# A change to a kernel

A Trainium2 kernel in raw Bass. Each change is traced through the code before it is run; then its result is given, and at the end why.

## The inputs

From the reference program:

~~~python
D_MODEL = 1024
BATCH = 1
SEQ = 512
DEPTH = 1
N_HEADS_A = 8
HEAD_DIM = 64
WIDTH_A = N_HEADS_A * HEAD_DIM
IDX_HEADS = 8
IDX_DIM = 64
TOPK_MAX = 256
N_HEADS_B = 8
WIDTH_B = N_HEADS_B * HEAD_DIM
N_BUCKETS = 32
MAX_DISTANCE = 128
PEER_HEADS = 8
N_KEYS = 128
N_EXPERTS = N_KEYS * N_KEYS
PEER_QDIM = 256
PEER_HALF = PEER_QDIM // 2
PEER_TOPK = 16
Q_BLOCK = 128
TOK_CHUNK = 128
EPS = 1e-6
IN_SPLIT_SIZES = (WIDTH_A, WIDTH_A, WIDTH_A,
                  IDX_HEADS * IDX_DIM, IDX_DIM, IDX_HEADS,
                  WIDTH_B, WIDTH_B, WIDTH_B,
                  D_MODEL, D_MODEL)
IN_WIDTH = 3 * WIDTH_A + IDX_HEADS * IDX_DIM + IDX_DIM + IDX_HEADS + 3 * WIDTH_B + 2 * D_MODEL
CHUNK = 64
N_META = 16
D_MIX = D_MODEL
D_ATTN = D_MIX // 2
N_HEADS = D_ATTN // HEAD_DIM
D_POOL = D_MIX - D_ATTN
POOL_WINDOWS = (2, 4, 8, 16)
N_POOL_GROUPS = len(POOL_WINDOWS)
POOL_GROUP_DIM = D_POOL // N_POOL_GROUPS
D_IN = 3 * D_ATTN + N_HEADS + D_POOL
def setup_inputs(seed=0):
    out = dict(first_inputs(seed))
    for name, value in second_inputs(seed + 1).items():
        if name != "x":
            out[name + "_2"] = value
    return out
def setup_inputs(seed=0):
    import zlib
    import numpy as np
    out = dict(_drawn_inputs(seed))
    spreads = {}
    factors = {'b_ada': 5.187,
     'norm1_g': 4.415,
     'norm2_g': 3.623,
     'rel_bias': 3.854,
     'q_norm_w_2': 6.209,
     'k_norm_w_2': 8.0}
    for name, (base, spread) in spreads.items():
        noise = np.random.default_rng([zlib.crc32(name.encode()), seed]).standard_normal(out[name].shape)
        drawn = base * np.exp(spread * noise) if base else spread * noise
        out[name] = __import__('jax').numpy.asarray(drawn.astype(out[name].dtype))
    for name, factor in factors.items():
        out[name] = (out[name] * factor).astype(out[name].dtype)
    return out
~~~

## The kernel

This version passes the check below. Parts that the changes do not touch are left out, as marked.

~~~python
import concourse.bass as bass
from concourse import mybir
from contextlib import ExitStack, contextmanager
P = 128
D = 1024
KT = D // P
T = 512
TT = T // P
META = 16
L2 = META + T
NH, DH = 8, 64
HP = NH // 2
TOPK = 128
BUCKETS = 32
REL = T + P - 1
PH, NK, PK = 8, 128, 16
ADA = 6 * D // P
FF = 2816 // P
EPS = 1e-6
GATED, TAKEN = -1e30, -3e38
SLOTS = 4
HIGHS = 2
G, GS = 2, 4
GROUPS = PK // G
BEST_AFTER = 2
IDX_SCALE = 64 ** -0.5 * 8 ** -0.5
B_ADA, G1, G2, GF, N1, N2, QN, PS, BF = 0, 48, 56, 64, 72, 80, 88, 90, 94
SMALL = 96
S_QK, S_KI, S_WI, S_V, S_GATE = 0, 20, 21, 22, 30
S_PROJ, S_OUT, S_WQ = 46, 54, 62
S_IN2, S_V2, S_FG, S_POOL, S_OUT2, S_UP, S_DOWN = 78, 90, 94, 95, 96, 104, 148
TILES = 172
V_QK, V_KI, V_WI, V_PROJ, V_OUT, V_IN2, V_V2, V_POOL, V_OUT2, V_UP = 0, 20, 21, 22, 30, 38, 50, 52, 53, 61
A_V, A_GATE, A_WQ = 0, 4, 20
SQ0, MS = [0, 8, 16, 24, 40], [0, 1, 2, 3, 12]
class Signal:
    CREDIT = 4
    def __init__(self, sem):
        self.sem = sem
    def ready(self, n):
        return n + 1 + self.CREDIT
    def free(self, n, depth):
        return n + 1 + self.CREDIT - depth
class Steps:
    def __init__(self, eng, sem):
        self.eng, self.sem, self.n, self.shift = eng, sem, 0, 0
    def __call__(self, instruction):
        instruction.then_inc(self.sem, 1)
        self.n += 1
    def wait(self):
        self.eng.wait_ge(self.sem, self.shift + self.n)
    @contextmanager
    def loop(self, count, per):
        with self.eng.Fori(0, count) as i:
            base, shift = self.n, self.shift
            self.shift = shift + i * per
            yield i
            assert self.n - base == per, (self.n - base, per)
        self.n, self.shift = base + per * count, shift
def program(nc, xT, metaT, cond, w_ada, small, onehot, rel_bias, w_stream, sub_keys, experts, outT):
    f32, u32, f32r = mybir.dt.float32, mybir.dt.uint32, mybir.dt.float32r
    ALU, ACT, AX = mybir.AluOpType, mybir.ActivationFunctionType, mybir.AxisListType.X
    rel_dram = nc.dram_tensor("rel_rows", (NH, REL + 1), f32, kind="Internal").ap()
    ctx = ExitStack()
    with ctx:
        def sb(name, shape, dtype=f32):
            return ctx.enter_context(nc.sbuf_tensor(name, shape, dtype))
        place = {}
        def sb_placed(name, shape, dtype=f32):
            place[name] = -(-nc.sbuf_base // 32) * 32
            return sb(name, shape, dtype)
        def over(name, shape, other, dtype=f32r, start=0):
            return nc.alloc_sbuf_tensor_at(name, shape, dtype, offset=place[other] + 4 * start)
        def sem(name):
            return ctx.enter_context(nc.semaphore(name))
# ... lines 76 to 86 left out
        ident = sb("ident", [P, P])
# ... lines 88 to 98 left out
        ARENA = 31100
        arena = sb_placed("arena", [P, ARENA])
        used = [0]
        def take(*shape):
            n = 1
            for s in shape:
                n *= s
            a = arena[:, used[0]:used[0] + n]
            used[0] += n
            assert used[0] <= ARENA, used[0]
            if len(shape) == 2:
                a = a.rearrange("p (a b) -> p a b", b=shape[1])
            if len(shape) == 3:
                a = a.rearrange("p (a b c) -> p a b c", b=shape[1], c=shape[2])
            return a
        def take_rounded(name, *shape):
            a = over(name, [P, *shape], "arena", start=used[0])
            take(*shape)
            return a
        qk = take(20, T)
        QI, KA, QA, KB, QB = 0, 4, 8, 12, 16
# ... lines 120 to 126 left out
        probT = [take(TT, P) for _ in range(2)]
        stage = [take(T) for _ in range(2)]
        stage_v = take(TT, P)
# ... lines 130 to 133 left out
        logit = [sq[:, c, 0:T] for c in range(2)]
# ... lines 135 to 198 left out
        stage2 = [take(L2) for _ in range(2)]
        stage2_v = take(TT + 1, P)
        logit2 = [take(L2) for _ in range(2)]
        probT2 = [take(TT + 1, P) for _ in range(2)]
# ... lines 203 to 213 left out
        psum = ctx.enter_context(nc.psum_tensor("psum", [P, 8 * 512], f32))
        def bank(b, width=512, start=0):
            return psum[:, b * 512 + start:b * 512 + start + width]
        def seam(b, width=L2):
            return psum[:, (b + 1) * 512 - META:(b + 1) * 512 - META + width]
        zs_all = [bank(2), bank(3, 384), bank(4, 256), bank(3, 128, 384)]
# ... lines 220 to 230 left out
        def signal(engine, name):
            s = Signal(sem(name))
            signals[engine].append(s)
            return s
# ... lines 235 to 254 left out
        s_done = signal("pe", "s_done")
        s_taken = signal("dve", "s_taken")
        exp_done = signal("act", "exp_done")
        p_done = signal("dve", "p_done")
        t_done = signal("pe", "t_done")
        t_taken = signal("act", "t_taken")
        pv_done = signal("pe", "pv_done")
        y_taken = signal("dve", "y_taken")
# ... lines 263 to 300 left out
        def start(eng, name):
            for s in signals[name]:
                eng.sem_inc(s.sem, Signal.CREDIT)
        def tell(eng, steps, s):
            steps.wait()
            eng.sem_inc(s.sem, 1)
# ... lines 307 to 310 left out
            def ada_load(j, n0, q=0, per=0):
                if n0 >= SLOTS:
                    eng.wait_ge(ada_used.sem, ada_used.free(n0 + q * per, SLOTS))
                eng.dma_start(ada[:, j, :], w_ada[n0 + q * per]).then_inc(ada_ready[j], 16)
            def refill(q, j):
                eng.wait_ge(tile_done.sem, tile_done.ready(q * SLOTS + j))
                eng.dma_start(ring[:, j, :], w_stream[(q + 1) * SLOTS + j]).then_inc(ring_ready[j], 16)
# ... lines 318 to 347 left out
        def _(pe):
            mm = nc.tensor.matmul
            start(pe, "pe")
            def tile(t0, j, q=0, per=0):
                n = t0 + j
                pe.wait_ge(w_split.sem, w_split.ready(n + q * per))
                return (w_high[:, n % HIGHS, :].rearrange("p (k m) -> p k m", m=P),
                        ring_low[:, n % SLOTS, :].rearrange("p (k m) -> p k m", m=P))
            def part(a, *index):
                return tuple(half[index] for half in a)
            def product(out, a, b, start, stop):
                mm(out, a[0], b[0], start=start, stop=False)
                mm(out, a[0], b[1], start=False, stop=False)
                return mm(out, a[1], b[0], start=False, stop=stop)
            def norm(c, with_meta):
                for k in range(KT):
                    pe.wait_ge(sq_ready.sem, sq_ready.ready(SQ0[c] + k))
                    if k == 0 and c:
                        pe.wait_ge(ms_ready.sem, ms_ready.ready(MS[c] - 1))
                    if with_meta:
                        mm(seam(2, META), ones[:], sq[:, k % 2, 0:META], start=k == 0, stop=k == KT - 1)
                    mm(bank(3), ones[:], sq[:, k % 2, META:], start=k == 0, stop=k == KT - 1)\
                        .then_inc(sq_used.sem, 1)
            def dense(out, w, rhs):
                for k in range(KT):
                    last = product(out, part(w, ALL, k), part(rhs, ALL, k), k == 0, k == KT - 1)
                return last
            def by_token(out, w, tokens):
                for k in range(KT):
                    last = product(out, part(hn_parts, ALL, k, tokens), part(w, ALL, k), k == 0, k == KT - 1)
                return last
            def tile_pair(t0, high, q=0, per=0):
                pe.wait_ge(w_split.sem, w_split.ready(t0 + 1 + q * per))
                low = ring_low[:, t0 % SLOTS:t0 % SLOTS + 2, :]
                return tuple(a.rearrange("p c (k m) -> p k c m", m=P) for a in (high[:], low))
            def pair_by_token(b, w):
                for i in range(TT):
                    last = by_token(bank(b + i // 2, 2 * P, i % 2 * 2 * P), w, slice(META + i * P, META + (i + 1) * P))
                last.then_inc(tile_done.sem, 2)
            ALL = slice(None)
# ... lines 388 to 390 left out
            for a in range(2):
                w = min(512, REL - a * 512)
                last = mm(bank(4 + a, w)[0:NH, :], rel_sb[:], onehot_sb[:, a * 512:a * 512 + w], start=True, stop=True)
            last.then_inc(rel_done.sem, 1)
            norm(0, False)
            rhs = part(hn_parts, ALL, ALL, slice(META, L2))
            pe.wait_ge(hn_ready.sem, hn_ready.ready(0))
            with pe.Fori(0, 5) as q:
# ... lines 399 to 406 left out
            pe.wait_ge(dense_dve.sem, dense_dve.free(V_WI, 2))
            w = part(w, ALL, ALL, slice(0, NH))
            for i in range(TT):
                last = by_token(bank(1, NH, i * NH), w, slice(META + i * P, META + (i + 1) * P))
            last.then_inc(tile_done.sem, 1)
            pe.wait_ge(dense_dve.sem, dense_dve.ready(V_KI))
            n = 0
            for i in range(1, TT):
                for h in range(NH):
                    pe.wait_ge(relu_done.sem, relu_done.free(n, 2))
                    r = slice(64 * (h % 2), 64 * (h % 2) + 64)
                    mm(bank(4 + n % 2, P * (i + 1)), qk[r, QI + h // 2, i * P:(i + 1) * P],
                       ki[r, 0:P * (i + 1)], start=True, stop=True).then_inc(idx_done.sem, 1)
                    n += 1
            pe.wait_ge(dense_dve.sem, dense_dve.ready(V_WI))
            with pe.Fori(0, 2) as q:
                for c, high in enumerate((w_high, v_high)):
                    w = tile_pair(S_V + 2 * c, high, q, 4)
                    pe.wait_ge(dense_act.sem, dense_act.free(A_V + q * 2 + c, 2))
                    pair_by_token(2 * c, w)
            units = [(e, i) for e in range(2) for i in range(TT)]
            U = len(units)
            pe.wait_ge(relu_done.sem, relu_done.ready(23))
            with pe.Fori(0, HP) as q:
                pe.wait_ge(staged.sem, staged.ready(q))
                for u in range(U + 1):
                    if u < U:
                        e, i = units[u]
                        r = slice(64 * e, 64 * e + 64)
                        pe.wait_ge(s_taken.sem, s_taken.free(q * U + u, 2))
                        mm(bank(2 + u % 2, P * (i + 1)), stage[0][r, i * P:(i + 1) * P],
                           stage[1][r, 0:P * (i + 1)], start=True, stop=True).then_inc(s_done.sem, 1)
                    if u % 2 == 1:
                        w = tile(S_GATE, u // 2, q, 4)
                        pe.wait_ge(dense_act.sem, dense_act.free(A_GATE + q * 4 + u // 2, 2))
                        dense(bank(u // 2 % 2), w, rhs).then_inc(tile_done.sem, 1)
                    if u >= 1:
                        w = u - 1
                        e, i = units[w]
                        pe.wait_ge(p_done.sem, p_done.ready(q * U + w))
                        pe.wait_ge(t_taken.sem, t_taken.free(q * U + w, 2))
                        for j in range(i + 1):
                            last = nc.tensor.transpose(bank(4 + w % 2, P, j * P),
                                                       logit[w % 2][:, j * P:(j + 1) * P], ident[:])
                        last.then_inc(t_done.sem, 1)
                        if w == 0:
                            pe.wait_ge(y_taken.sem, y_taken.free(q, 1))
                        pe.wait_ge(t_taken.sem, t_taken.ready(q * U + w))
                        for j in range(i + 1):
                            last = mm(bank(6, P, i * P)[64 * e:64 * e + 64, :], stage_v[:, j, 64 * e:64 * e + 64],
                                      probT[w % 2][:, j, :], start=j == 0, stop=j == i)
                        last.then_inc(pv_done.sem, 1)
            pe.wait_ge(y_taken.sem, y_taken.ready(HP - 1))
            with pe.Fori(0, HP) as q:
                pe.wait_ge(staged.sem, staged.ready(HP + q))
                for e in range(2):
                    pe.wait_ge(sp_done.sem, sp_done.free((q * 2 + e) * TT, 1))
                    for i in reversed(range(TT)):
                        mm(zs_all[i], stage[0][:, i * P:(i + 1) * P], stage_h[e][:, i * P:T],
                           start=True, stop=True).then_inc(z_done.sem, 1)
                    for n, i in enumerate(reversed(range(TT))):
                        item = (q * 2 + e) * TT + n
                        pe.wait_ge(sp_gated.sem, sp_gated.ready(item))
                        pe.wait_ge(a_done.sem, a_done.free(item, 2))
                        mm(us_all[n][:, 0:T - i * P], stage[0][:, i * P:(i + 1) * P], stage_h[e][:, i * P:T],
                           start=True, stop=False)
                        mm(us_all[n][:, 0:P], ident[:], strict[:], start=False, stop=False)
                        for j in range(i, TT):
                            last = mm(us_all[n][:, (j - i) * P:T - i * P], neg_tri[:] if j == i else neg_ones[:],
                                      sp[j], start=False, stop=j == TT - 1)
                        last.then_inc(u_done.sem, 1)
                    pe.wait_ge(a_done.sem, a_done.ready((q * 2 + e) * TT + TT - 1))
                    if e == 0:
                        pe.wait_ge(yb_taken.sem, yb_taken.free(q, 1))
                    for i in range(TT):
                        last = mm(bank(6, T - i * P, i * P)[64 * e:64 * e + 64, :],
                                  stage_v[:, i, 64 * e:64 * e + 64], az[i], start=i == 0, stop=i == TT - 1)
                    last.then_inc(yb_done.sem, 1)
            pe.wait_ge(yb_taken.sem, yb_taken.ready(HP - 1))
            pe.wait_ge(dense_act.sem, dense_act.ready(A_WQ - 1))
            with pe.Fori(0, 2) as q:
                for j in range(4):
                    w = tile(S_PROJ, j, q, 4)
                    pe.wait_ge(dense_dve.sem, dense_dve.free(V_PROJ + q * 4 + j, 2))
                    for e in range(2):
                        for k in range(HP):
                            last = product(bank(2 * (j % 2) + e), part(w, ALL, HP * e + k),
                                           (y_high[e][:, k, :], y_low[:, HP * e + k, :]), k == 0, k == HP - 1)
                    last.then_inc(tile_done.sem, 1)
            pe.wait_ge(dense_dve.sem, dense_dve.ready(V_OUT - 1))
# ... lines 497 to 523 left out
            def v_rows(n, g, first, last_one):
                s = g % GS
                pe.wait_ge(diag_done.sem, diag_done.ready(n + g))
                for c in range(G):
                    for a in range(2):
                        last = mm(bank(2 + a), diag[:, s, c * P:(c + 1) * P], rows[:, s, c, D + a * 512:D + (a + 1) * 512],
                                  start=first and c == 0, stop=last_one and c == G - 1)
                last.then_inc(rows_used.sem, 1)
            with pe.Fori(0, TT) as n:
# ... lines 533 to 544 left out
                last.then_inc(f_done.sem, 1)
            norm(2, False)
            norm(3, True)
            pe.wait_ge(hn_ready.sem, hn_ready.ready(2))
            meta = part(hn_parts, ALL, ALL, slice(0, META))
            with pe.Fori(0, 3) as q:
                for j in range(4):
                    w = tile(S_IN2, j, q, 4)
                    pe.wait_ge(dense_dve.sem, dense_dve.free(V_IN2 + q * 4 + j, 2))
                    dense(seam(4 + 2 * (j % 2), META), w, meta)
                    dense(bank(5 + 2 * (j % 2)), w, rhs).then_inc(tile_done.sem, 1)
            pe.wait_ge(dense_dve.sem, dense_dve.ready(V_V2 - 1))
            for c, high in enumerate((w_high, v2_high)):
                w = tile_pair(S_V2 + 2 * c, high)
                by_token(bank(4 + c, 2 * P)[0:META, :], w, slice(0, META))
                pair_by_token(2 * c, w)
            w = tile(S_FG, 0)
            w = part(w, ALL, ALL, slice(0, NH))
            dense(seam(6, META)[0:NH, :], w, meta)
            last = dense(bank(7)[0:NH, :], w, rhs)
            last.then_inc(tile_done.sem, 1)
            pe.wait_ge(dense_dve.sem, dense_dve.ready(V_POOL - 1))
            for n in range(8):
                pe.wait_ge(sq_ready.sem, sq_ready.ready(4 * KT + n))
                pe.wait_ge(ms_ready.sem, ms_ready.ready(3 + n))
                mm(seam(2, META), half_ones[:], sq[:, n % 2, 0:META], start=True, stop=True)
                mm(bank(3), half_ones[:], sq[:, n % 2, META:], start=True, stop=True).then_inc(sq_used.sem, 1)
            pe.wait_ge(cum_done.sem, cum_done.ready(0))
            for i in range(TT):
                last = nc.tensor.transpose(bank(0, NH, i * NH), cum[0:NH, META + i * P:META + (i + 1) * P],
                                           ident[0:NH, 0:NH])
            last.then_inc(cumt_done.sem, 1)
            pe.wait_ge(ms_ready.sem, ms_ready.ready(11))
            for h in range(NH):
                pe.wait_ge(cumr_taken.sem, cumr_taken.free(h, 1))
                mm(seam(4, META), cum_pick[h], cum[0:NH, 0:META], start=True, stop=True)
                mm(bank(5), cum_pick[h], cum[0:NH, META:], start=True, stop=True).then_inc(cumr_done.sem, 1)
            pe.wait_ge(cumr_taken.sem, cumr_taken.ready(NH - 1))
            with pe.Fori(0, HP) as q:
                pe.wait_ge(staged.sem, staged.ready(2 * HP + q))
                for u in range(U + 1):
                    if u < U:
                        e, i = units[u]
                        r = slice(64 * e, 64 * e + 64)
                        pe.wait_ge(s_taken.sem, s_taken.free(HP * U + q * U + u, 2))
                        lhsT = stage2[0][r, META + i * P:META + (i + 1) * P]
                        mm(seam(2 + 2 * (u % 2), META), lhsT, stage2[1][r, 0:META], start=True, stop=True)
                        mm(bank(3 + 2 * (u % 2), P * (i + 1)), lhsT, stage2[1][r, META:META + P * (i + 1)],
                           start=True, stop=True).then_inc(s_done.sem, 1)
                    if u >= 1:
                        w = u - 1
                        e, i = units[w]
                        item = HP * U + q * U + w
                        pe.wait_ge(p_done.sem, p_done.ready(item))
                        pe.wait_ge(t_taken.sem, t_taken.free(item, 2))
                        nc.tensor.transpose(bank(0, P, (w % 2) * P), logit2[w % 2][:, 0:P], ident[:])
                        for j in range(i + 1):
                            last = nc.tensor.transpose(bank(6 + w % 2, P, j * P),
                                                       logit2[w % 2][:, META + j * P:META + (j + 1) * P], ident[:])
                        last.then_inc(t_done.sem, 1)
                        if w == 0:
                            pe.wait_ge(y_taken.sem, y_taken.free(HP + q, 1))
                        pe.wait_ge(t_taken.sem, t_taken.ready(item))
                        out = bank(1, P, i * P)[64 * e:64 * e + 64, :]
                        mm(out, stage2_v[:, TT, 64 * e:64 * e + 64], probT2[w % 2][:, TT, :],
                           start=True, stop=False)
                        for j in range(i + 1):
                            last = mm(out, stage2_v[:, j, 64 * e:64 * e + 64],
                                      probT2[w % 2][:, j, :], start=False, stop=j == i)
                        last.then_inc(pv_done.sem, 1)
            w = tile(S_POOL, 0)
            pe.wait_ge(pooled_done.sem, pooled_done.ready(0))
            pe.wait_ge(y_taken.sem, y_taken.ready(2 * HP - 1))
            for g in range(4):
                last = product(bank(2 + g), part(w, ALL, g), (pooled_high[:, g, :], pooled_low[:, g, :]), True, True)
            last.then_inc(tile_done.sem, 1)
            pe.wait_ge(dense_dve.sem, dense_dve.ready(V_POOL))
            with pe.Fori(0, 2) as q:
                for j in range(4):
                    w = tile(S_OUT2, j, q, 4)
                    pe.wait_ge(dense_dve.sem, dense_dve.free(V_OUT2 + q * 4 + j, 2))
                    dense(bank(j % 2), w, (mix_high, mix_low)).then_inc(tile_done.sem, 1)
            norm(4, False)
            pe.wait_ge(hn_ready.sem, hn_ready.ready(3))
            with pe.Fori(0, FF // 2) as q:
                for j in range(4):
                    w = tile(S_UP, j, q, 4)
                    if j % 2 == 0:
                        pe.wait_ge(dense_dve.sem, dense_dve.free(V_UP + q * 2 + j // 2, 2))
                    dense(bank(j), w, rhs).then_inc(tile_done.sem, 1)
            pe.wait_ge(dense_dve.sem, dense_dve.ready(V_UP + FF - 1))
# ... lines 636 to 646 left out
        def _(act):
# ... lines 648 to 650 left out
            def hold():
                act.sem_inc(held["act"], 1)
# ... lines 653 to 657 left out
            def high_parts(c, first, shift=None):
                for k in range(KT):
                    act.wait_ge(normed.sem, normed.ready(c * KT + k))
                    if shift is None:
                        ins = op(hn_high[:, k, first:], hn[:, k, first:], ACT.Copy)
                    else:
                        ins = op(hn_high[:, k, first:], hn[:, k, first:], ACT.Identity, bias=shift[:, k:k + 1])
                    ins.then_inc(high_ready.sem, 1)
            def norm(c, first):
                for k in range(KT):
                    act.wait_ge(sq_used.sem, sq_used.free(SQ0[c] + k, 2))
                    op(sq[:, k % 2, first:], x[:, k, first:], ACT.Square).then_inc(sq_ready.sem, 1)
                act.wait_ge(ms_ready.sem, ms_ready.ready(MS[c]))
                op(rstd[:, first:], rstd[:, first:], ACT.Sqrt).then_inc(root_ready.sem, 1)
# ... lines 672 to 683 left out
            with act.Fori(0, 2) as q:
                for c in range(2):
                    act.wait_ge(tile_done.sem, tile_done.ready(S_V + q * 4 + 2 * c + 1))
                    hold()
                    op(v[:, :, bass.ds((q * 2 + c) * 2 * P, 2 * P)],
                       bank(2 * c, 1024).rearrange("p (a b) -> p a b", b=2 * P), ACT.Copy).then_inc(dense_act.sem, 1)
            units = [(e, i) for e in range(2) for i in range(TT)]
            U = len(units)
            def gate(q, j):
                act.wait_ge(tile_done.sem, tile_done.ready(S_GATE + q * 4 + j))
                hold()
                op(gates[:, q * 4 + j, :], bank(j % 2), ACT.Copy).then_inc(dense_act.sem, 1)
            def softmax_pair(base, lg, width, copy, between=None):
                for u in range(U + 1):
                    if u < U:
                        w = width(units[u][1])
                        act.wait_ge(s_taken.sem, s_taken.ready(base + u))
                        op(lg[u % 2][:, 0:w], lg[u % 2][:, 0:w], ACT.Exp, bias=col[:, 2 + u % 2:3 + u % 2],
                           accum_out=col[:, 4 + u % 2:5 + u % 2]).then_inc(exp_done.sem, 1)
                    if between and u % 2 == 1:
                        between(u // 2)
                    if u >= 1:
                        act.wait_ge(t_done.sem, t_done.ready(base + u - 1))
                        act.wait_ge(pv_done.sem, pv_done.free(base + u - 1, 2))
                        copy(u - 1, units[u - 1][1])
            def copy_a(u, i):
                op(probT[u % 2][:, 0:i + 1, :], bank(4 + u % 2, P * (i + 1)).rearrange("p (a b) -> p a b", b=P),
                   ACT.Copy).then_inc(t_taken.sem, 1)
            with act.Fori(0, HP) as q:
                softmax_pair(q * U, logit, lambda i: P * (i + 1), copy_a, lambda j: gate(q, j))
            with steps.loop(HP, 16) as q:
                for e in range(2):
                    act.wait_ge(yb_done.sem, yb_done.free(q * 2 + e, 1))
                    item = (q * 2 + e) * TT
                    act.wait_ge(z_done.sem, z_done.ready(item + TT - 1))
                    for i in reversed(range(TT)):
                        steps(op(az[i], zs_all[i], ACT.Abs))
# ... lines 721 to 726 left out
                    for n, i in enumerate(reversed(range(TT))):
                        act.wait_ge(u_done.sem, u_done.ready(item + n))
                        op(az[i], us_all[n][:, 0:T - i * P], ACT.Exp).then_inc(a_done.sem, 1)
            for m in (0, 8, 4, 12):
# ... lines 731 to 734 left out
            def best_weights(n):
                act.wait_ge(best_done.sem, best_done.ready(n))
                op(best[:], best[:], ACT.Exp, bias=col[:, 8:9], accum_out=col[:, 9:10])\
                    .then_inc(best_exp.sem, 1)
            def query(n, j):
                act.wait_ge(tile_done.sem, tile_done.ready(S_WQ + n + j))
                act.wait_ge(key_done.sem, key_done.free(n + j, 2))
                op(qh[j % 2][:], bank(j % 2), ACT.Copy).then_inc(dense_act.sem, 1)
                act.wait_ge(key_done.sem, key_done.ready(n + j))
                hold()
                scores = sc[:, :, j, :] if isinstance(n, int) else sc[:, :, bass.ds(n + j, 1), :]
                src = bank(2 + j % 2).rearrange("p (a b) -> p a b", b=P)
                op(scores, src if isinstance(n, int) else src.unsqueeze(2), ACT.Copy).then_inc(key_taken.sem, 1)
            def token_rows(n):
                act.wait_ge(htok_done.sem, htok_done.ready(n))
                op(h_tok[:, n, :], psum[:, (4 + 2 * (n % 2)) * 512:(6 + 2 * (n % 2)) * 512], ACT.Copy)\
                    .then_inc(htok_taken.sem, 1)
# ... lines 752 to 761 left out
            def diagonals(n, g):
                s = g % GS
                act.wait_ge(coef_done.sem, coef_done.ready(n + g))
                for c in range(G):
                    ins = op(diag[:, s, c * P:(c + 1) * P], ident[:], ACT.Copy, scale=coef[:, s, c:c + 1])
                    if c == G - 1:
                        steps.wait()
                        ins.then_inc(diag_done.sem, 1)
                    else:
                        steps(ins)
            def gelus(n, best_n=None):
                for g in range(GROUPS):
                    act.wait_ge(pre_done.sem, pre_done.ready(n + g))
                    op(pre[:, g % GS, :], pre[:, g % GS, :], ACT.Gelu).then_inc(gelu_done.sem, 1)
                    diagonals(n, g)
                    if g == BEST_AFTER and best_n is not None:
                        best_weights(best_n)
            def sum_out(j):
                act.wait_ge(rows_used.sem, rows_used.ready(j * (PH * GROUPS) + (PH * GROUPS - 1)))
                act.wait_ge(f_done.sem, f_done.free(j, 1))
                op(acc[:], psum[:, 2 * 512:4 * 512], ACT.Copy).then_inc(acc_done.sem, 1)
            with steps.loop(TT - 1, PH * GROUPS * (G - 1)) as j:
                with steps.loop(PH, GROUPS * (G - 1)) as h:
# ... lines 785 to 789 left out
            sum_out(TT - 1)
            act.wait_ge(x_ready.sem, x_ready.ready(1))
            norm(2, META)
            act.wait_ge(x_ready.sem, x_ready.ready(2))
            act.wait_ge(meta_loaded, 16)
            norm(3, 0)
            high_parts(2, 0)
            for n in range(8):
                act.wait_ge(dense_dve.sem, dense_dve.ready(V_IN2 + n))
                act.wait_ge(sq_used.sem, sq_used.free(4 * KT + n, 2))
                op(sq[:, n % 2, :], big[:, n, :], ACT.Square).then_inc(sq_ready.sem, 1)
                act.wait_ge(ms_ready.sem, ms_ready.ready(4 + n))
                op(rstd[:], rstd[:], ACT.Sqrt).then_inc(root_ready.sem, 1)
            act.wait_ge(fg_done.sem, fg_done.ready(0))
            steps(op(lf2[0:NH, :], lf2[0:NH, :], ACT.Exp, scale=-1.0))
            steps.wait()
            op(lf2[0:NH, :], lf2[0:NH, :], ACT.Ln, bias=1.0).then_inc(fg_exp.sem, 1)
            for h in range(NH):
                act.wait_ge(cumr_done.sem, cumr_done.ready(h))
                op(cum_row[:, h, :], seam(4), ACT.Copy, scale=-1.0).then_inc(cumr_taken.sem, 1)
            def copy_2(u, i):
                steps(op(probT2[u % 2][:, TT, :], bank(0, P, (u % 2) * P), ACT.Copy))
                steps(op(probT2[u % 2][:, 0:i + 1, :],
                         bank(6 + u % 2, P * (i + 1)).rearrange("p (a b) -> p a b", b=P), ACT.Copy))
                steps.wait()
                act.sem_inc(t_taken.sem, 1)
            with steps.loop(HP, 2 * U) as q:
                softmax_pair(HP * U + q * U, logit2, lambda i: META + P * (i + 1), copy_2)
            act.wait_ge(x_ready.sem, x_ready.ready(3))
            norm(4, META)
            high_parts(3, META)
            with act.Fori(0, FF // 2) as q:
                for j in range(2):
                    act.wait_ge(tile_done.sem, tile_done.ready(S_UP + q * 4 + 2 * j))
                    act.wait_ge(dense_dve.sem, dense_dve.free(V_UP + q * 2 + j, 2))
                    op(silu[j][:], bank(2 * j), ACT.Silu).then_inc(up_silu.sem, 1)
        @block.gpsimd
        def _(pool):
            start(pool, "pool")
            steps = Steps(pool, own["pool"])
            select = nc.gpsimd.affine_select
            for a, value in ((ident, 0.0), (ones, 1.0), (neg_ones, -1.0), (neg_tri, -1.0),
                             (half_ones, 0.0), (causal, 0.0), (strict, 0.0)):
                steps(nc.gpsimd.memset(a[:], value))
            steps(nc.gpsimd.iota(iota16[:], pattern=[[1, PK]], base=0, channel_multiplier=0,
                                 allow_small_or_imprecise_dtypes=True))
            steps.wait()
            steps(select(out=ident[:], in_=ident[:], compare_op=ALU.not_equal, fill=1.0, base=0,
                         pattern=[[-1, P]], channel_multiplier=1))
            steps(select(out=neg_tri[:], in_=neg_tri[:], compare_op=ALU.is_ge, fill=0.0, base=0,
# ... lines 840 to 844 left out
            steps.wait()
            steps(nc.gpsimd.tensor_tensor(ident_r[:], ident[:], ones[:], ALU.mult))
            for e in range(2):
                steps.wait()
# ... lines 849 to 864 left out
            def split(first, last):
                with steps.loop((last - first) // SLOTS, 2 * SLOTS) as q:
                    for j in range(SLOTS):
                        split_tile(first + j, q, SLOTS)
            def split_pairs(first, rounds, second_high):
                pool.wait_ge(tile_done.sem, tile_done.ready(first - 1))
                with steps.loop(rounds, 2 * SLOTS) as q:
                    for j in range(SLOTS):
                        split_tile(first + j, q, SLOTS, second_high[:, j - 2, :] if j >= 2 else None, SLOTS)
                for n in range(first + rounds * SLOTS, first + rounds * SLOTS + 2):
                    split_tile(n, depth=SLOTS)
# ... lines 876 to 885 left out
            split(S_GATE + 2, 48)
            pool.wait_ge(y_taken.sem, y_taken.ready(HP - 1))
            for e in range(2):
                steps.wait()
                steps(nc.gpsimd.memset(stage_h[e][64 * (1 - e):64 * (1 - e) + 64, :], 0.0))
            tell(pool, steps, half_zeroed)
            with pool.Fori(0, HP) as q:
                for e in range(2):
                    for n, i in enumerate(reversed(range(TT))):
# ... lines 895 to 897 left out
                        select(out=d, in_=d, compare_op=ALU.is_gt, fill=0.0, base=0, pattern=[[1, P]],
                               channel_multiplier=-1).then_inc(sp_gated.sem, 1)
            pool.wait_ge(yb_taken.sem, yb_taken.ready(HP - 1))
            nc.gpsimd.dma_start(keys[:], sub_keys).then_inc(keys_loaded, 16)
            split(48, 80)
            def gathers(n, h):
                for g in range(GROUPS):
                    s = g % GS
                    pool.wait_ge(rows_used.sem, rows_used.free(n + g, GS))
                    pool.sem_inc(held["pool"], 1)
                    steps(nc.gpsimd.tensor_copy(eslot[:, s, :], eidx[:, 0, bass.ds(h * PK + g * G, G)]))
                    steps.wait()
                    pool.sem_inc(held["pool"], 1)
                    for c in range(G):
                        nc.gpsimd.indirect_dma_start(
                            rows[:, s, c, :], None, experts,
                            bass.IndirectOffsetOnAxis(ap=eslot[:, s, c:c + 1], axis=0)).then_inc(rows_ready[s], 16)
# ... lines 915 to 925 left out
        def _(dve):
            V = nc.vector
            start(dve, "dve")
            steps = Steps(dve, own["dve"])
            def hold():
                dve.sem_inc(held["dve"], 1)
            def sync():
                steps.wait()
                hold()
            def stt(out, a, s, b, op0, op1):
                return V.scalar_tensor_tensor(out=out, in0=a, scalar=s, in1=b, op0=op0, op1=op1)
            def ttr(out, a, b, op0, op1, accum):
                return V.tensor_tensor_reduce(out=out, in0=a, in1=b, scale=1.0,
                                              scalar=0.0 if op1 == ALU.add else TAKEN,
                                              op0=op0, op1=op1, accum_out=accum)
            def ada_tiles(q, js, n0, per=SLOTS):
                for j in js:
                    dve.wait_ge(ada_ready[j], 16 * (n0 // SLOTS + 1) + q * (16 * per // SLOTS))
                    sync()
                    steps(ttr(junk_ada, ada[:, j, :],
                              cvec[:], ALU.mult, ALU.add, col[:, j:j + 1]))
                    steps.wait()
                    dve.sem_inc(ada_used.sem, 1)
            def ada_store(q, n0, per=SLOTS):
                sync()
                steps(V.tensor_tensor(mod[:, bass.ds(q * per + n0, SLOTS)], col[:, 0:SLOTS],
                                      vec[:, bass.ds(q * per + (B_ADA + n0), SLOTS)], ALU.add))
# ... lines 953 to 987 left out
            def low_part(low, raw, high):
                steps(V.tensor_copy(high, raw))
                steps.wait()
                steps(V.tensor_tensor(low, raw, high.bitcast(f32), ALU.subtract))
            norm(0, META, gain1, 0, mod[:, 0:KT])
            def qk_out(q, j):
                dve.wait_ge(tile_done.sem, tile_done.ready(S_QK + q * 4 + j))
                steps(V.tensor_scalar(qk[:, q * 4 + j, :], bank(j % 2), 1.0, None, ALU.mult))
                tell(dve, steps, dense_dve)
# ... lines 997 to 1038 left out
            U = len(units)
            def finish_unit(base, u, lg, w):
                dve.wait_ge(exp_done.sem, exp_done.ready(base + u))
                steps(V.reciprocal(col[:, 6 + u % 2:7 + u % 2], col[:, 4 + u % 2:5 + u % 2]))
                steps.wait()
                steps(V.tensor_scalar(lg[u % 2][:, 0:w], lg[u % 2][:, 0:w], col[:, 6 + u % 2:7 + u % 2],
                                      None, ALU.mult))
                tell(dve, steps, p_done)
# ... lines 1047 to 1049 left out
            with steps.loop(HP, 3 + 5 * U + 2) as q:
                dve.wait_ge(s_done.sem, s_done.free(q * U, 1))
                dve.wait_ge(pv_done.sem, pv_done.free(q * U, 1))
                hold()
                steps(V.tensor_copy(stage[0], qk[:, q + QA, :]))
# ... lines 1055 to 1057 left out
                for u in range(U + 1):
                    if u < U:
                        e, i = units[u]
                        w = P * (i + 1)
                        lg = logit[u % 2][:, 0:w]
                        dve.wait_ge(s_done.sem, s_done.ready(q * U + u))
                        dve.wait_ge(t_done.sem, t_done.free(q * U + u, 2))
                        hold()
                        steps(stt(lg, bank(2 + u % 2, w), 0.125, bias[:, q * 2 + e, T - w:T], ALU.mult, ALU.add))
# ... lines 1067 to 1071 left out
                    if u >= 1:
                        finish_unit(q * U, u - 1, logit, P * (units[u - 1][1] + 1))
                dve.wait_ge(pv_done.sem, pv_done.ready(q * U + U - 1))
                hold()
                low_part(y_low[:, q, :], bank(6), y_high[0][:, q, :])
                tell(dve, steps, y_taken)
            dve.wait_ge(half_zeroed.sem, half_zeroed.ready(0))
            with steps.loop(HP, 4 + 2 * TT + 2) as q:
# ... lines 1080 to 1086 left out
                for e in range(2):
                    item = (q * 2 + e) * TT
                    dve.wait_ge(u_done.sem, u_done.free(item, 1))
                    for n, i in enumerate(reversed(range(TT))):
                        dve.wait_ge(soft_done.sem, soft_done.ready(item + n))
                        steps(stt(sp[i], zs_all[i], 0.0, az[i], ALU.max, ALU.add))
                        tell(dve, steps, sp_done)
# ... lines 1094 to 1119 left out
            def bc(a, dims, axis):
                return a.unsqueeze(axis).to_broadcast(dims)
# ... lines 1122 to 1180 left out
            CHOOSE = 1 + 2 + 4 + 2 + 3 + 2 + 3 + 1 + 1 + 2 + 1 + 6 + 1 + 1 + 1
            junks = [hn[:].rearrange("p a b -> p (a b)")[:, c * D:(c + 1) * D] for c in range(G)]
            def dots(n, slot_count, g):
                s = g % GS
                dve.wait_ge(rows_ready[s], slot_count)
                sync()
                for c in range(G):
                    steps(ttr(junks[c], rows[:, s, c, 0:D], h_cur[:], ALU.mult, ALU.add, pre[:, s, c:c + 1]))
                tell(dve, steps, pre_done)
            def weights(n, h, g):
                s = g % GS
                dve.wait_ge(gelu_done.sem, gelu_done.ready(n))
                hold()
                steps(V.tensor_tensor(coef[:, s, :], pre[:, s, :], wgt[:, 0, bass.ds(h * PK + g * G, G)], ALU.mult))
                tell(dve, steps, coef_done)
            GROUP = G + 1
            def experts_of_head(j, h, also_next):
                base = j * (PH * GROUPS) + h * GROUPS
                parts = choose(j + 1, h, j * PH + h + PH) if also_next else iter(())
                for g in range(GROUPS):
                    dots(base + g, j * (PH * GROUPS // GS * 16 * G) + h * (GROUPS // GS * 16 * G)
                         + (g // GS + 1) * 16 * G, g)
                    weights(base + g, h, g)
                    next(parts, None)
            def begin_tile(j):
                sync()
                steps(V.tensor_copy(eidx[:, 0, :], eidx[:, 1, :]))
                steps(V.tensor_copy(wgt[:, 0, :], wgt[:, 1, :]))
                steps(V.tensor_copy(h_cur[:], h_tok[:, j, :]))
                tell(dve, steps, idx_ready)
            def tile_of_tokens(j, also_next):
                with steps.loop(PH, GROUPS * GROUP + (CHOOSE if also_next else 0)) as h:
                    experts_of_head(j, h, also_next)
                if also_next:
                    begin_tile(j + 1)
                dve.wait_ge(f_done.sem, f_done.ready(j))
                hold()
                for k in range(KT):
                    xs = x[:, k, bass.ds(j * P + META, P)]
                    steps(stt(xs, bank(4, P, k * P), mod[:, 40 + k:41 + k], xs, ALU.mult, ALU.add))
# ... lines 1221 to 1287 left out
            with steps.loop(HP, 3 + 5 * U + 2) as q:
                base = q * U + HP * U
                dve.wait_ge(s_done.sem, s_done.free(base, 1))
                dve.wait_ge(pv_done.sem, pv_done.free(base, 1))
                hold()
                steps(V.tensor_copy(stage2[0], big[:, q, :]))
# ... lines 1294 to 1296 left out
                for u in range(U + 1):
                    if u < U:
                        e, i = units[u]
                        w = META + P * (i + 1)
                        lg = logit2[u % 2][:, 0:w]
                        dve.wait_ge(s_done.sem, s_done.ready(base + u))
                        dve.wait_ge(t_done.sem, t_done.free(base + u, 2))
                        hold()
                        steps(stt(lg, seam(2 + 2 * (u % 2), w), cum_tok[:, i, bass.ds(q * 2 + e, 1)],
# ... lines 1306 to 1311 left out
                    if u >= 1:
                        finish_unit(base, u - 1, logit2, META + P * (units[u - 1][1] + 1))
                dve.wait_ge(pv_done.sem, pv_done.ready(base + U - 1))
                hold()
                low_part(mix_low[:, q, :], bank(1), mix_high[:, q, :])
# ... lines 1317 to 1344 left out
def tiles(w):
    k, m = w.shape
    return w.reshape(k // P, P, m // P, P).transpose(2, 1, 0, 3).reshape(m // P, P, k)
def columns(vector):
    return vector.reshape(-1, P).T
def kernel(**inputs):
# ... lines 1351 to 1360 left out
    both = np.concatenate([a["w_proj_a"][0], a["w_proj_b"][0]], axis=0)
# ... lines 1362 to 1368 left out
        tiles(pad(wi, P)), tiles(np.concatenate([va, vb, ga, gb], axis=1)), tiles(both),
# ... lines 1370 to 1379 left out
        np.zeros((P, 1), w_in.dtype)], axis=1)
# ... lines 1381 to 1394 left out
    args = [nc.dram_tensor(n, v.shape, mybir.dt.from_np(v.dtype), kind="ExternalInput").ap()
            for n, v in arrays.items()]
    out = nc.dram_tensor("outT", (D, T), mybir.dt.float32, kind="ExternalOutput").ap()
# ... lines 1398 to 1401 left out
~~~

## The check

Each version is built for the chip and then run in the instruction-level simulator with its race detector on. The run must end, and the outputs must be finite and agree with the reference within bounds. A version can fail by a data race, a semaphore race, a deadlock, NaN or inf, wrong values, a read of memory that it has not written, or a refusal by the build. The simulator fills memory that was never written with NaN and refuses most reads of bytes that still belong to an earlier tile. The race detector takes semaphore waits and drains, with what follows from them, as order. Queue order serves between TensorE's matmuls and transposes, except in the row-tile case below; on another engine it does not order a compute instruction's write after an earlier compute instruction's read, whatever the distance. It also counts as data races, when nothing orders them, two engines on one PSUM bank and 32-partition quadrant, reads included; two matmuls from different row tiles of one tiling mode into one bank and quadrant; and two Pool instructions in which different Q7 cores both read or both write the same 16 partitions, the cores being counted from each operand's start partition. A wait on an engine's compute instruction covers its earlier compute instructions. Most reads of SBUF or PSUM bytes last written under another tensor's name are refused, padding included.

## Change 1, to the kernel above

~~~diff
--- before.py
+++ after.py
@@ -429,33 +429,40 @@
             pe.wait_ge(relu_done.sem, relu_done.ready(23))
             with pe.Fori(0, HP) as q:
                 pe.wait_ge(staged.sem, staged.ready(q))
-                for u in range(U + 1):
-                    if u < U:
-                        e, i = units[u]
-                        r = slice(64 * e, 64 * e + 64)
-                        pe.wait_ge(s_taken.sem, s_taken.free(q * U + u, 2))
-                        mm(bank(2 + u % 2, P * (i + 1)), stage[0][r, i * P:(i + 1) * P],
-                           stage[1][r, 0:P * (i + 1)], start=True, stop=True).then_inc(s_done.sem, 1)
-                    if u % 2 == 1:
+                def scores(u):
+                    e, i = units[u]
+                    r = slice(64 * e, 64 * e + 64)
+                    pe.wait_ge(s_taken.sem, s_taken.free(q * U + u, 2))
+                    mm(bank(2 + u % 2, P * (i + 1)), stage[0][r, i * P:(i + 1) * P],
+                       stage[1][r, 0:P * (i + 1)], start=True, stop=True).then_inc(s_done.sem, 1)
+                def transposes(u):
+                    pe.wait_ge(p_done.sem, p_done.ready(q * U + u))
+                    pe.wait_ge(t_taken.sem, t_taken.free(q * U + u, 2))
+                    for j in range(units[u][1] + 1):
+                        last = nc.tensor.transpose(bank(4 + u % 2, P, j * P),
+                                                   logit[u % 2][:, j * P:(j + 1) * P], ident[:])
+                    last.then_inc(t_done.sem, 1)
+                def values(u):
+                    e, i = units[u]
+                    if u == 0:
+                        pe.wait_ge(y_taken.sem, y_taken.free(q, 1))
+                    pe.wait_ge(t_taken.sem, t_taken.ready(q * U + u))
+                    for j in range(i + 1):
+                        last = mm(bank(6, P, i * P)[64 * e:64 * e + 64, :], stage_v[:, j, 64 * e:64 * e + 64],
+                                  probT[u % 2][:, j, :], start=j == 0, stop=j == i)
+                    last.then_inc(pv_done.sem, 1)
+                scores(0)
+                for u in range(U + 2):
+                    if u + 1 < U:
+                        scores(u + 1)
+                    if u % 2 == 1 and u < U:
                         w = tile(S_GATE, u // 2, q, 4)
                         pe.wait_ge(dense_act.sem, dense_act.free(A_GATE + q * 4 + u // 2, 2))
                         dense(bank(u // 2 % 2), w, rhs).then_inc(tile_done.sem, 1)
-                    if u >= 1:
-                        w = u - 1
-                        e, i = units[w]
-                        pe.wait_ge(p_done.sem, p_done.ready(q * U + w))
-                        pe.wait_ge(t_taken.sem, t_taken.free(q * U + w, 2))
-                        for j in range(i + 1):
-                            last = nc.tensor.transpose(bank(4 + w % 2, P, j * P),
-                                                       logit[w % 2][:, j * P:(j + 1) * P], ident[:])
-                        last.then_inc(t_done.sem, 1)
-                        if w == 0:
-                            pe.wait_ge(y_taken.sem, y_taken.free(q, 1))
-                        pe.wait_ge(t_taken.sem, t_taken.ready(q * U + w))
-                        for j in range(i + 1):
-                            last = mm(bank(6, P, i * P)[64 * e:64 * e + 64, :], stage_v[:, j, 64 * e:64 * e + 64],
-                                      probT[w % 2][:, j, :], start=j == 0, stop=j == i)
-                        last.then_inc(pv_done.sem, 1)
+                    if 1 <= u <= U:
+                        transposes(u - 1)
+                    if u >= 2:
+                        values(u - 2)
             pe.wait_ge(y_taken.sem, y_taken.ready(HP - 1))
             with pe.Fori(0, HP) as q:
                 pe.wait_ge(staged.sem, staged.ready(HP + q))
@@ -582,36 +589,43 @@
             pe.wait_ge(cumr_taken.sem, cumr_taken.ready(NH - 1))
             with pe.Fori(0, HP) as q:
                 pe.wait_ge(staged.sem, staged.ready(2 * HP + q))
-                for u in range(U + 1):
-                    if u < U:
-                        e, i = units[u]
-                        r = slice(64 * e, 64 * e + 64)
-                        pe.wait_ge(s_taken.sem, s_taken.free(HP * U + q * U + u, 2))
-                        lhsT = stage2[0][r, META + i * P:META + (i + 1) * P]
-                        mm(seam(2 + 2 * (u % 2), META), lhsT, stage2[1][r, 0:META], start=True, stop=True)
-                        mm(bank(3 + 2 * (u % 2), P * (i + 1)), lhsT, stage2[1][r, META:META + P * (i + 1)],
-                           start=True, stop=True).then_inc(s_done.sem, 1)
-                    if u >= 1:
-                        w = u - 1
-                        e, i = units[w]
-                        item = HP * U + q * U + w
-                        pe.wait_ge(p_done.sem, p_done.ready(item))
-                        pe.wait_ge(t_taken.sem, t_taken.free(item, 2))
-                        nc.tensor.transpose(bank(0, P, (w % 2) * P), logit2[w % 2][:, 0:P], ident[:])
-                        for j in range(i + 1):
-                            last = nc.tensor.transpose(bank(6 + w % 2, P, j * P),
-                                                       logit2[w % 2][:, META + j * P:META + (j + 1) * P], ident[:])
-                        last.then_inc(t_done.sem, 1)
-                        if w == 0:
-                            pe.wait_ge(y_taken.sem, y_taken.free(HP + q, 1))
-                        pe.wait_ge(t_taken.sem, t_taken.ready(item))
-                        out = bank(1, P, i * P)[64 * e:64 * e + 64, :]
-                        mm(out, stage2_v[:, TT, 64 * e:64 * e + 64], probT2[w % 2][:, TT, :],
-                           start=True, stop=False)
-                        for j in range(i + 1):
-                            last = mm(out, stage2_v[:, j, 64 * e:64 * e + 64],
-                                      probT2[w % 2][:, j, :], start=False, stop=j == i)
-                        last.then_inc(pv_done.sem, 1)
+                def scores(u):
+                    e, i = units[u]
+                    r = slice(64 * e, 64 * e + 64)
+                    pe.wait_ge(s_taken.sem, s_taken.free(HP * U + q * U + u, 2))
+                    lhsT = stage2[0][r, META + i * P:META + (i + 1) * P]
+                    mm(seam(2 + 2 * (u % 2), META), lhsT, stage2[1][r, 0:META], start=True, stop=True)
+                    mm(bank(3 + 2 * (u % 2), P * (i + 1)), lhsT, stage2[1][r, META:META + P * (i + 1)],
+                       start=True, stop=True).then_inc(s_done.sem, 1)
+                def transposes(u):
+                    item = HP * U + q * U + u
+                    pe.wait_ge(p_done.sem, p_done.ready(item))
+                    pe.wait_ge(t_taken.sem, t_taken.free(item, 2))
+                    nc.tensor.transpose(bank(0, P, (u % 2) * P), logit2[u % 2][:, 0:P], ident[:])
+                    for j in range(units[u][1] + 1):
+                        last = nc.tensor.transpose(bank(6 + u % 2, P, j * P),
+                                                   logit2[u % 2][:, META + j * P:META + (j + 1) * P], ident[:])
+                    last.then_inc(t_done.sem, 1)
+                def values(u):
+                    e, i = units[u]
+                    if u == 0:
+                        pe.wait_ge(y_taken.sem, y_taken.free(HP + q, 1))
+                    pe.wait_ge(t_taken.sem, t_taken.ready(HP * U + q * U + u))
+                    out = bank(1, P, i * P)[64 * e:64 * e + 64, :]
+                    mm(out, stage2_v[:, TT, 64 * e:64 * e + 64], probT2[u % 2][:, TT, :],
+                       start=True, stop=False)
+                    for j in range(i + 1):
+                        last = mm(out, stage2_v[:, j, 64 * e:64 * e + 64],
+                                  probT2[u % 2][:, j, :], start=False, stop=j == i)
+                    last.then_inc(pv_done.sem, 1)
+                scores(0)
+                for u in range(U + 2):
+                    if u + 1 < U:
+                        scores(u + 1)
+                    if 1 <= u <= U:
+                        transposes(u - 1)
+                    if u >= 2:
+                        values(u - 2)
             w = tile(S_POOL, 0)
             pe.wait_ge(pooled_done.sem, pooled_done.ready(0))
             pe.wait_ge(y_taken.sem, y_taken.ready(2 * HP - 1))
~~~

### Trace

1. The diff, hunk by hunk.
- Hunk 1, first attention: the loop body becomes `scores`, `transposes` and `values`. `scores(0)` is hoisted, the loop runs to `U + 2`, and `values` trails by one more trip. It touches banks 2/3 (scores), 4/5 (transposes), 6 (values), 0/1 (gates), `stage`, `stage_v`, `logit`, `probT`, and semaphores `s_taken`, `s_done`, `p_done`, `t_taken`, `t_done`, `y_taken`, `pv_done`, `dense_act`, `tile_done`.
- Hunk 2, second attention: the same reordering. It touches banks 2..5 (scores by `seam`), bank 0 at columns 0 or 128 plus banks 6/7 (transposes), bank 1 (values), `stage2`, `stage2_v`, `logit2`, `probT2`, and the same semaphores without the gate.

2. Order on TensorE, hunk 1, with U = 8 (2 heads, 4 blocks).
- Before the loop: S0.
- u=0: S1.
- u=1: S2, gate 0, T0.
- u=2: S3, T1, V0.
- u=3: S4, gate 1, T2, V1.
- u=7: gate 3, T6, V5.
- u=8: T7, V6.
- u=9: V7.

The guard `u % 2 == 1 and u < U` stops a gate at u=9, so gates are still 0..3. Scores, transposes and values run eight times each, in unit order, so every count still matches.

3. Does hunk 1 deadlock? `scores(u+1)` waits `s_taken.free(..., 2)`, which is unit u-1 taken. VectorE takes u-1 after `s_done.ready(u-1)` and `t_done.free(u-1, 2)`, which is T(u-3), issued two trips earlier.
- T(u-1) waits `p_done.ready(u-1)`. That comes from `finish_unit` after VectorE's unit u, which needs S(u) from the trip before and T(u-2), also from the trip before. It also needs exp(u-1).
- ScalarE reaches exp(u-1) after copy(u-3), which needs T(u-3) and V(u-5), both issued. A gate met on the way is from trip u-2 or earlier.
- V(u-2) waits copy(u-2). ScalarE does this after exp(u-1), with `t_done.ready(u-2)` from trip u-1 and `pv_done.free(u-2, 2)`, which is V(u-4) from trip u-2.

With numbers, at u=2: S3 needs unit 1 taken, T1 needs p_done 1, which needs S2 and T0, and V0 needs copy 0. Every edge points backwards. No cycle on the printed lines.

4. Gate placement: `dense_act.free(A_GATE + q * 4 + u // 2, 2)` waits two gates back, which ScalarE empties in `between(u // 2)`. Tile order is unchanged. The weight-splitting lines are partly left out, but their order of consumption is not altered.

5. Are hunk 1's buffers still protected with values one trip later?
- Bank 4 + u%2: T(u) waits `t_taken.free(..., 2)`, so copy(u-2) has finished reading. copy(u-1) reads the other bank: T1 writes bank 5 while copy 0 reads bank 4, which are separate banks.
- `probT[u % 2]`: ScalarE waits `pv_done.free(base + u - 1, 2)` before each copy, so it cannot overwrite what V(u-2) reads.
- `logit[u % 2]`: VectorE's `t_done.free(q * U + u, 2)` orders the overwrite after T(u-2).
- Bank 2 + u%2: S(u) waits s_taken of u-2. This also separates S2 (rows 0..63) from S4 (rows 64..127) in bank 2.
- Bank 6: values groups still run whole, one after another, so no `start` falls inside an open group there. Other TensorE work between them goes to other banks.

Hunk 1 holds.

6. Turn of q in hunk 1: VectorE refills `stage` after `s_done.free(q * U, 1)` and `pv_done.free(q * U, 1)`, the latter being V7 of the old trip. The first values wait `y_taken.free(q, 1)`. The added last trip u=9 is covered by these.

7. Hunk 2 shares bank 0 between both parities: `nc.tensor.transpose(bank(0, P, (u % 2) * P), ...)`. ScalarE reads it in `copy_2`: `op(probT2[u % 2][:, TT, :], bank(0, P, (u % 2) * P), ACT.Copy)`. Unit 0 uses columns 0..127, unit 1 columns 128..255, of the same 2 KiB bank and all four quadrants. Can T1 overlap copy 0?

8. The removed order: in the old loop TensorE waited `t_taken.ready(item)` for unit w before V(w), and T(w+1) came after on that queue. So copy(w) had always left bank 0 before T(w+1). In the new order at u=2: S3, T1, then V0. The wait `t_taken.ready(HP * U + q * U + 0)` now stands behind T1.

9. Do T1's own waits cover copy 0? At q=0, item = 32 + 1 = 33. `t_taken.free(33, 2)` is 33 + 1 + 4 - 2 = 36, while `ready(32)` is 37. So it requires only unit 31's copy, from the first attention.
- `p_done.ready(33)` needs exp 1 through `exp_done.ready(base + 1)`. In `softmax_pair`, exp 1 is issued at u=1 before `copy(0)`, so it does not cover copy 0.
- S3's wait is unit 1 taken by VectorE. That unit needs no ScalarE copy.
- VectorE's unit 2, in front of finish 1, waits `t_done.free(..., 2)`, which is T0 finished on TensorE, not copy 0. exp 2 would follow copy 0, but T1 does not wait for it.

Nothing orders ScalarE's bank 0 read of unit 0 against TensorE's bank 0 write of unit 1. The same holds at u=5 (T4 against copy 3) and u=8 (T7 against copy 6).

10. Disjoint columns do not help. The Trainium skill's PSUM page states that two engines on one bank × quadrant collide even at disjoint columns, so this is a PSUM bank conflict.

11. The rest of hunk 2: banks 6/7 alternate, scores alternate bank pairs 2,3 and 4,5 under s_taken, bank 1 is read only after the last values, and `probT2` is held by the same `pv_done` wait. The wait graph is that of step 3 without gates, so no hang precedes the conflict. Shapes and dtypes are unchanged, and no memory is added.

12. Weighing: hunk 1 is ordered throughout because its transpose banks alternate. Hunk 2 loses the ordering that the shared bank 0 depended on, in every head pair and on unordered accesses rather than on one schedule. The forecast is a data race, ScalarE's `copy_2` read of bank 0 against TensorE's next transpose into bank 0.

Verdict before the run: it fails with a data race (chance of passing: 4 in 100).

### Result

The version failed with a data race.

~~~text
PsumBankConflict: PSUM bank conflict (core 0): PE WRITE(psum) and the earlier Activation READ(psum) both use PSUM bank 0, partitions 0-31, and nothing orders them: the earlier instruction is Activation instruction #1173 and engine PE is only synchronized with Activation instructions through #1172.
Prior Instruction I-4232 : ACT Activation wait:S[pv_done]>=R[Activation_tmp_4229] out=[dt.float32@arena_set+26192:[[31100, 128], [1, 128]]] in=[dt.float32@psum_set:[[4096, 128], [1, 128]], 0, 1, 0] func=ActivationFunctionType.Copy  update:S[act_step]++1
Current Instruction I-2660 :  PE Matmult wait:S[t_taken]>=R[PE_tmp_2639] out=[dt.float32@psum_set+128:[[4096, 128], [1, 128]]] in=[dt.float32@ident_set:[[128, 128], [1, 128]], dt.float32@arena_set+25152:[[31100, 128], [1, 128]]] start_tensor_calc=True stop_tensor_calc=True is_transpose=True tile_size=(128, 128) tile_position=(0, 0) 
~~~

## Trying a fix

Steps 8 to 10 found it: the earlier Activation #1173 is `copy_2` reading `psum_set` at offset 0, and I-2660 is the odd unit's transpose at `psum_set+128`. PE knows only #1172. The repair must make every transpose await the preceding unit's copy, because both parities share bank 0.

~~~diff
--- before.py
+++ after.py
@@ -601,5 +601,5 @@
                     item = HP * U + q * U + u
                     pe.wait_ge(p_done.sem, p_done.ready(item))
-                    pe.wait_ge(t_taken.sem, t_taken.free(item, 2))
+                    pe.wait_ge(t_taken.sem, t_taken.free(item, 1))
                     nc.tensor.transpose(bank(0, P, (u % 2) * P), logit2[u % 2][:, 0:P], ident[:])
                     for j in range(units[u][1] + 1):
~~~

`free(item, 1)` equals `ready(item - 1)`, signalled after both copies of the preceding unit, so bank 0 is read before the next transpose writes it. The new risk is a hang: T(u-1) now needs copy(u-2), which needs T(u-2), exp(u-1) and V(u-4), all fed by earlier trips. At a turn of q, the previous copy 7 was already awaited by V7. No count changes. Only a race hidden behind this one in the unprinted lines remains a doubt. Chance of passing: 93 in 100.

The patched version passed the check.

The run confirms that awaiting the preceding unit's copy closes the bank 0 race and brings no hang; the patched version was not run on a chip. The patch cures the fault with more order than needed. Only the transpose into bank 0 has to await that copy, not every transpose as the try says: the wait also holds the transposes into banks 6/7, which alternate, so their overlap with that copy is given up. The values still trail, and the first attention needs no such wait. Neither hunk was run alone.

## Why change 1 failed

The rule, in the message and on the Trainium skill's PSUM page, goes by bank and quadrant; disjoint columns do not help.

In the passing kernel `pe.wait_ge(t_taken.sem, t_taken.ready(item))` before each unit's value products kept bank 0 safe, since the next transposes were queued behind it.

By that page an overlap on the chip raises `PSUM_COLLISION`, and the colliding reads mostly get wrong data; not run there.

The trace in hindsight. Steps 7 to 10 decided it, and they hold: the shared bank 0, the displaced wait, 36 against 37, and the bank rule. The issue order of step 2, the waits of step 3 and the items of step 9 agree with the code.

The patched version keeps the first attention's new order and the second's trailing values. Its pass settles for the simulator what steps 3, 5 and 6 say of the first attention. For the second it supports step 11's reading of the other buffers, but with the stronger wait in place. Step 4 touched weight-splitting lines that are partly left out; that run found no fault there either. VectorE's signals on `s_taken`, on which steps 3 and 9 and the try's argument against a hang rely, also stand in left-out lines.

To carry over. When a software pipeline is deepened by moving a consumer behind the next producer, list the waits that move with it, and check every PSUM bank shared by both parities by bank and quadrant, not by column.
